# A change to a kernel

A Trainium2 kernel in Tile for eight cores. Each change is traced through the code before it is run; then its result is given, and at the end why.

## The inputs

From the reference program:

~~~python
D_MODEL = 1024
BATCH = 1
SEQ = 512
DEPTH = 2
DEC_BATCH = 1
DEC_SEQ = 512
PAST_LEN = 128
GRID_W = 64
HEAD_DIM = 64
EPS = 1e-6
ATTN_HEADS = 8
ATTN_KV_HEADS = 2
Q_BLOCK = 128
ROPE_THETA = 10000.0
GLA_HEADS = 4
GLA_RANK = 16
GLA_TAU = 16.0
GLA_CHUNK = 64
MLSTM_HEADS = 4
MLSTM_CHUNK = 64
ATTN_W = ATTN_HEADS * HEAD_DIM
KV_W = ATTN_KV_HEADS * HEAD_DIM
GLA_W = GLA_HEADS * HEAD_DIM
MLSTM_W = MLSTM_HEADS * HEAD_DIM
MIX_W = ATTN_W + GLA_W + MLSTM_W
D_FF = 2816
CONV_WIDTH = 3
IN_SPLITS = (ATTN_W, KV_W, KV_W,
             GLA_W, GLA_W, GLA_W, GLA_W, 2 * GLA_RANK,
             MLSTM_W, MLSTM_W, MLSTM_W, MLSTM_W, 4 * MLSTM_HEADS)
IN_DIM = sum(IN_SPLITS)
kernel_name = "hybrid_bidir_encoder_heads"
_drawn_inputs = setup_float32
def setup_float32(seed: int = 0) -> dict:
    key = jax.random.key(0)
    ks = jax.random.split(key, 20)
    f32 = jnp.float32
    nrm = lambda k, shape, scale: scale * jax.random.normal(k, shape, f32)
    gain = lambda k, shape: 1.0 + 0.02 * jax.random.normal(k, shape, f32)
    f_bias = jnp.linspace(3.0, 6.0, MLSTM_HEADS, dtype=f32)
    mlstm_gate_b = jnp.concatenate([nrm(ks[9], (DEPTH, 2, MLSTM_HEADS), 0.1),
                                    f_bias + nrm(ks[10], (DEPTH, 2, MLSTM_HEADS), 0.1)], axis=1)
    return {
        'x_prompt': jax.random.normal(ks[0], (BATCH, SEQ, D_MODEL), f32),
        'x_sample': jax.random.normal(ks[1], (DEC_BATCH, DEC_SEQ, D_MODEL), f32),
        'norm_mix_g': gain(ks[2], (DEPTH, D_MODEL)),
        'w_in': nrm(ks[3], (DEPTH, D_MODEL, IN_DIM), D_MODEL ** -0.5),
        'attn_qn_g': gain(ks[4], (DEPTH, HEAD_DIM)),
        'attn_kn_g': gain(ks[5], (DEPTH, HEAD_DIM)),
        'gla_gate_w2': nrm(ks[6], (DEPTH, 2, GLA_RANK, GLA_W), GLA_RANK ** -0.5),
        'gla_gate_b': nrm(ks[7], (DEPTH, 2, GLA_W), 0.1),
        'gla_norm_g': gain(ks[8], (DEPTH, HEAD_DIM)),
        'mlstm_gate_b': mlstm_gate_b,
        'mlstm_norm_g': gain(ks[11], (DEPTH, HEAD_DIM)),
        'w_out': nrm(ks[12], (DEPTH, MIX_W, D_MODEL), MIX_W ** -0.5),
        'norm_ffn_g': gain(ks[13], (DEPTH, D_MODEL)),
        'w_up': nrm(ks[14], (DEPTH, D_MODEL, 2 * D_FF), D_MODEL ** -0.5),
        'conv_w': nrm(ks[15], (DEPTH, CONV_WIDTH, 2 * D_FF), CONV_WIDTH ** -0.5),
        'conv_b': nrm(ks[16], (DEPTH, 2 * D_FF), 0.02),
        'w_down': nrm(ks[17], (DEPTH, D_FF, D_MODEL), D_FF ** -0.5),
    }
def setup_float32(seed=0):
    import zlib
    import numpy as np
    out = dict(_drawn_inputs(seed))
    spreads = {}
    factors = {'attn_qn_g': 8.0,
     'attn_kn_g': 8.0,
     'gla_gate_b': 2.803,
     'gla_norm_g': 5.219,
     'mlstm_norm_g': 3.19,
     'norm_ffn_g': 2.768,
     'conv_b': 2.809}
    for name, (base, spread) in spreads.items():
        noise = np.random.default_rng([zlib.crc32(name.encode()), seed]).standard_normal(out[name].shape)
        drawn = base * np.exp(spread * noise) if base else spread * noise
        out[name] = jnp.asarray(drawn.astype(out[name].dtype))
    for name, factor in factors.items():
        out[name] = (out[name] * factor).astype(out[name].dtype)
    return out
def setup_inputs():
    return {k: jnp.asarray(v).astype(jnp.bfloat16) for k, v in setup_float32(0).items()}
~~~

## The kernel

This version passes the check below. Parts that the changes do not touch are left out, as marked.

~~~python
import math
import numpy as np
import concourse.bass as bass
from concourse import mybir
from concourse.libnrt import PhysicalAddress, get_dma_mask_from_physical, logical_to_physical_core_id
BF = mybir.dt.bfloat16
F32 = mybir.dt.float32
F16 = mybir.dt.float16
ACT = mybir.ActivationFunctionType
OP = mybir.AluOpType
AX = mybir.AxisListType
ET = mybir.EngineType
EPS = 1e-6
NARM = 512
ds = bass.ds
def input_shard_spec():
    return {}
def _tables():
    r = np.arange(512)
    row, col = (r // 64).astype(np.float32), (r % 64).astype(np.float32)
    inv = np.power(np.float32(10000.0), -np.arange(16, dtype=np.float32) / np.float32(16)).astype(np.float32)
    ang = np.stack([row[:, None] * inv, col[:, None] * inv], axis=1)
    c, s = np.cos(ang), np.sin(ang)
    cc = np.stack([c, c], axis=2).reshape(512, 64)
    ss = np.stack([-s, s], axis=2).reshape(512, 64)
    tok = lambda a: a.reshape(4, 128, 64).transpose(1, 0, 2).reshape(128, 256)
    i = np.arange(128)
    ident = np.eye(128)
    trif = (i[:, None] <= i[None, :]).astype(np.float32)
    trib = (i[:, None] >= i[None, :]).astype(np.float32)
    lo, hi = (i <= 63).astype(np.float32)[:, None], (i > 63).astype(np.float32)[:, None]
    blo, bhi = (i < 63).astype(np.float32)[:, None], (i >= 63).astype(np.float32)[:, None]
    b16 = np.concatenate([ident, trif, trib, -np.ones((128, 128)), trif - lo, trib - bhi, hi, lo, bhi, blo], axis=1).astype(np.float16)
    sel = np.zeros((128, 2), np.float32)
    sel[0, 0] = sel[32, 1] = -1.0
    b32 = np.concatenate([ident, ident[::-1], -trif, -trib, sel], axis=1).astype(np.float32)
    return b16, b32, np.concatenate([tok(cc), tok(ss)], axis=1).astype(np.float32)
def _mates(arm, dists):
    rank = arm.logical % 8
    base = arm.logical - rank
    out = []
    for d in dists:
        lg = base + (rank ^ d)
        ph = logical_to_physical_core_id(lg, arm.node_id_4, trn_type="TRN2")
        out.append((rank ^ d, PhysicalAddress.from_phys(ph), get_dma_mask_from_physical(arm.pa.phys, ph)))
    return rank, out
def _engines(mates, n):
    taken, res = 0, []
    for _, _, m in mates:
        free = [e for e in range(16) if (m & ~taken) >> e & 1][:n]
        assert len(free) == n
        mask = sum(1 << e for e in free)
        taken |= mask
        res.append(mask)
    return res
def kernel(tc, ins, outs):
    nc = tc.nc
    V, S, P, G = nc.vector, nc.scalar, nc.tensor, nc.gpsimd
    pools = [
        tc.tile_pool(name="const", bufs=1),
        tc.tile_pool(name="wts", bufs=1),
        tc.tile_pool(name="wk", bufs=1),
        tc.tile_pool(name="ps", bufs=1, space=bass.MemoryType.PSUM),
    ]
    cp, wp, wk, pp = [p.__enter__() for p in pools]
    def mm(shape=(128, 512), dt=F32):
        return pp.tile(list(shape), dt, name="mm", tag="mm", bufs=5)
    def acc(shape=(128, 512), dt=F32):
        return pp.tile(list(shape), dt, name="acc", tag="acc", bufs=3)
    def after(a, b):
        tc.add_manual_dep(a.ins, b.ins.name, mybir.DependencyInfo(mybir.DependencyClass.Sync, mybir.DependencyReason.DATA), reason="order")
    def table(name, *prev):
        i = S.preload_act_table_set(name)
        for p in prev:
            after(i, p)
        return i
    LNEXP, SILU = "natural_log_exp_and_others", "silu_and_others"
# ... lines 78 to 80 left out
    t16, t32, trope = _tables()
    c16d, c32d = nc.inline_tensor(t16, name="tab16"), nc.inline_tensor(t32, name="tab32")
    roped = nc.inline_tensor(trope, name="tabrope")
    NC16, NC32 = t16.shape[1], t32.shape[1]
    xf = wp.tile([128, 4, 1024], BF, name="xf", tag="WD")
    for arm in tc.SwitchCoreId([ET.Activation], n=128):
        src = ins["x_prompt" if arm.logical % 8 < 4 else "x_sample"][0]
        for T in range(4):
            S.dma_start(out=xf[:, T, :], in_=src[T * 128 : T * 128 + 128, :])
    c16 = cp.tile([128, NC16], F16, name="c16")
    c32 = cp.tile([128, NC32], F32, name="c32")
    grow = cp.tile([32, 128], BF, name="grow")
# ... lines 93 to 95 left out
    W = [dict(), dict()]
    q = nc.sync
    def load_in(l, gate=None):
        d = W[l]
        win = ins["w_in"][l].rearrange("(k p) c -> p k c", p=128)
        d["F"] = wp.tile([128, 8, 384], BF, name="WF", tag="WF")
        d["T"] = wp.tile([128, 8, 512], BF, name="WT", tag="WT")
        d["G"] = wp.tile([128, 8, 16], BF, name="WG", tag="WG")
        d["3"] = wp.tile([128, 8, 36], BF, name="WF3", tag="WF3")
        out = []
        out.append(q.dma_start(out=d["3"][:, :, 0:32], in_=win[:, :, 1792:1824]))
        out.append(q.dma_start(out=d["G"][:], in_=win[:, :, 2848:2864]))
        out.append(q.dma_start(out=d["T"][:, :, 0:128], in_=win[:, :, ds(jS * 128, 128)]))
        for i, e in enumerate((512 + (jS // 2) * 64, 640 + (jS // 2) * 64)):
            out.append(q.dma_start(out=d["T"][:, :, 128 + i * 64 : 192 + i * 64], in_=win[:, :, ds(e, 64)]))
        for i, o in enumerate((1280, 1536, 2592, 2336)):
            out.append(q.dma_start(out=d["T"][:, :, 256 + i * 64 : 320 + i * 64], in_=win[:, :, ds(jS * 64 + o, 64)]))
        for i, o in ((0, 1824), (1, 2080), (2, 768), (4, 1024)):
            out.append(q.dma_start(out=d["F"][:, :, i * 64 : i * 64 + 64], in_=win[:, :, ds(jS * 64 + o, 64)]))
        return out
    def fix_in(l):
        d = W[l]
        gv = d["G"][:].rearrange("p k (g h) -> p k g h", h=4)
        V.tensor_copy(d["3"][:, :, 32:36].unsqueeze(3), gv[:, :, :, ds(jV, 1)])
        G.tensor_copy(d["F"][:, :, 192:256], d["F"][:, :, 128:192])
        G.tensor_copy(d["F"][:, :, 320:384], d["F"][:, :, 256:320])
    def load_mid(l):
        d = W[l]
        d["O"] = wp.tile([128, 8, 1024], BF, name="WO", tag="WO")
        wo = ins["w_out"][l]
        return [
            q.dma_start(out=d["O"][:, 0:8:2, :], in_=wo[0:512, :].rearrange("(s p) c -> p s c", p=128)),
            q.dma_start(out=d["O"][0:64, 1:8:2, :], in_=wo[512:768, :].rearrange("(s p) c -> p s c", p=64)),
            q.dma_start(out=d["O"][64:128, 1:8:2, :], in_=wo[768:1024, :].rearrange("(s p) c -> p s c", p=64)),
        ]
    def load_up(l):
        d = W[l]
        d["U"] = wp.tile([128, 8, 1408], BF, name="WU", tag="WU", bufs=1)
        wu = ins["w_up"][l].rearrange("(k p) c -> p k c", p=128)
        return [
            q.dma_start(out=d["U"][:, :, 0:640], in_=wu[:, :, ds(jS * 704, 640)]),
            q.dma_start(out=d["U"][:, :, 640:1280], in_=wu[:, :, ds(jS * 704 + 2816, 640)]),
            q.dma_start(out=d["U"][:, :, 1280:1344], in_=wu[:, :, ds(jS * 704 + 640, 64)]),
            q.dma_start(out=d["U"][:, :, 1344:1408], in_=wu[:, :, ds(jS * 704 + 640 + 2816, 64)]),
        ]
    def load_dn(l, part):
        d = W[l]
        wd = ins["w_down"][l]
        if part == 0:
            d["D"] = wp.tile([128, 4, 6, 1024], BF, name="WD", tag="WD", bufs=1)
        out = []
        for r in (0, 1) if part == 0 else (2, 3):
            out.append(q.dma_start(out=d["D"][:, r, 0:5, :], in_=wd[r * 704 : r * 704 + 640, :].rearrange("(c p) n -> p c n", p=128)))
        if part == 1:
            out.append(q.dma_start(out=d["D"][0:64, :, 5, :], in_=wd.rearrange("(r f) n -> f r n", r=4)[640:704, :, :]))
        return out
    load_in(0)
    w2 = [cp.tile([96, 128], BF, name=f"w2{l}") for l in range(2)]
# ... lines 154 to 158 left out
    q.dma_start(out=c32[:], in_=c32d[:, :])
    rope = wk.tile([128, 512], F32, name="rope", tag="EB")
    q.dma_start(out=rope[:], in_=roped[:, :])
    gbb = cp.tile([128, 2, 4, 4], BF, name="gbb")
# ... lines 163 to 167 left out
    nrm = cp.tile([128, 4, 2, 64], BF, name="nrm")
    for i, k in enumerate(("attn_qn_g", "attn_kn_g", "gla_norm_g", "mlstm_norm_g")):
        q.dma_start(out=nrm[:, i].rearrange("p l d -> p (l d)"), in_=ins[k][:, :].rearrange("l d -> (l d)").partition_broadcast(128))
    load_mid(0)
    cpr = wk.tile([16, 704], BF, name="cpr", tag="dcl")
    q.dma_start(out=cpr[0:12, :], in_=ins["conv_w"][:, :, :].rearrange("l w (s f) -> (l w s) f", s=2)[:, ds(jS * 704, 704)])
    q.dma_start(out=cpr[12:16, :], in_=ins["conv_b"][:, :].rearrange("l (s f) -> (l s) f", s=2)[:, ds(jS * 704, 704)])
    load_up(0)
    ident, trif, trib, neg1, RF, RB = (c16[:, i * 128 : i * 128 + 128] for i in range(6))
    uF, uB = c16[:, 768:770], c16[:, 770:772]
    cosT = rope[:, 0:256].rearrange("p (t d) -> p t d", t=4)
    sinT = rope[:, 256:512].rearrange("p (t d) -> p t d", t=4)
    id32, rev32, ntf, ntb = (c32[:, i * 128 : i * 128 + 128] for i in range(4))
    sel = c32[:, 512:514]
    eps = cp.tile([128, 1], F32, name="eps")
    V.memset(eps[:], EPS)
    ln8 = cp.tile([128, 1], F32, name="ln8")
    V.memset(ln8[:], -math.log(8.0))
    one = cp.tile([128, 1], F32, name="one")
    V.memset(one[:], 1.0)
    zero = cp.tile([128, 1], F32, name="zero")
    V.memset(zero[:], 0.0)
    identb = cp.tile([128, 128], BF, name="identb")
    V.tensor_copy(identb[:], ident)
    negf = cp.tile([128, 128], F32, name="negf")
    V.memset(negf[:], -1.0)
    cap = []
    for dr, tri in enumerate((trif, trib)):
        c_ = cp.tile([128, 128], BF, name=f"cap{dr}")
# ... lines 197 to 200 left out
    gcol = cp.tile([128, 32], F32, name="gcol")
    V.tensor_copy(gcol[:], gp_[:, 0:32])
    x = wk.tile([128, 1024], F32, name="x")
    HT = wk.tile([128, 4, 8, 128], F16, name="HT")
    AR = wk.tile([128, 4, 6, 128], F16, name="AR")
    MR = AR[:, :, 0:2, :]
    NCH = ((0, 512), (512, 256), (768, 256))
    OUT = [nc.dram_tensor(f"gath{i}", [8, 128, w], BF) for i, (_, w) in enumerate(NCH)]
    MRow = wk.tile([64, 512], F32, name="MRow")
    G.memset(MRow[:], 0.0)
    MNat = wk.tile([64, 512], F32, name="MNat")
    G.memset(MNat[:], 0.0)
    acp = wk.tile([128, 2, 4, 33], F32, name="acp")
    G.memset(acp[:], 0.0)
    ba16 = wk.tile([96, 512], F16, name="ba16")
    G.memset(ba16[:], 0.0)
    G.memset(ba16[64:65, :], 1.0)
    TK = wk.tile([128, 4, 322], F16, name="TK")
    G.memset(TK[:, :, 0:1], 1.0)
    G.memset(TK[:, :, 321:322], 1.0)
    Tb = wk.tile([128, 4, 64], BF, name="Tb")
    G.memset(Tb[:], 0.0)
    NS = 21
# ... lines 224 to 228 left out
    cc = cc_cm.__enter__()
    sems = list(cc.sems)
    def exchange(src, dst, acq):
        sem = sems.pop(0)
        for arm in tc.SwitchCoreId([ET.Pool], n=NARM):
            rank, mates = _mates(arm, range(4))
            cc.remote_dma_fused(
                [
                    bass.RemoteDMATransfer(
                        dma_engine_mask=m,
                        srcs=[src(lg & 3)],
                        dsts=[bass.Dst(dst(rank & 3), rid=pa.rid, pnc=pa.pnc, write_sem=sem.sem)],
                    )
                    for (lg, pa, _), m in zip(mates, _engines(mates, 4))
                ]
            )
        cc.wait_inc(sem, 16, acquire=[acq])
    def normed(src, rstd, gi, put, eng):
        xs = wk.tile([128, 1024], F16, name="xs", tag="xs", bufs=2)
        V.tensor_scalar(xs[:, 0:512], src[:, 0:512], rstd, None, OP.mult)
        if eng == 0:
            S.activation(xs[:, 512:1024], src[:, 512:1024], ACT.Copy, scale=rstd)
        else:
            V.tensor_scalar(xs[:, 512:1024], src[:, 512:1024], rstd, None, OP.mult)
        for h in range(2):
            tp = mm((128, 1024), F16)
            for k in range(4):
                kk = h * 4 + k
                P.transpose(tp[:, k * 128 : k * 128 + 128], xs[:, kk * 128 : kk * 128 + 128], ident)
            tv = tp[:, 0:512].rearrange("p (k t) -> p k t", k=4)
            o = put(h)
            if h == 0:
                V.tensor_tensor(o, tv, gcol[:, gi * 8 : gi * 8 + 4].unsqueeze(2).to_broadcast([128, 4, 128]), OP.mult)
            else:
                for k in range(4):
                    S.activation(o[:, k, :], tv[:, k, :], ACT.Copy, scale=gcol[:, gi * 8 + 4 + k : gi * 8 + 5 + k])
    for T in range(4):
        ss = wk.tile([128, 4], F32, name="ss", bufs=4)
        junk = wk.tile([128, 1024], BF, name="junk", tag="xs", bufs=2)
# ... lines 268 to 273 left out
    def res_norm_gather(gi, yo, first=None):
        ss = wk.tile([128, 4], F32, name="ss", bufs=4)
        junk = wk.tile([128, 1024], BF, name="junk", tag="xs", bufs=2)
        for h in range(2):
            hs = slice(h * 512, h * 512 + 512)
            V.tensor_tensor(x[:, hs], x[:, hs], yo[h][:], OP.add)
            S.activation(junk[:, hs], x[:, hs], ACT.Square, accum_out=ss[:, h : h + 1])
            if h == 0:
                V.tensor_scalar(ss[:, 0:1], ss[:, 0:1], 1.0 / 1024, EPS, OP.mult, OP.add)
        S.activation(ss[:, 2:3], ss[:, 1:2], ACT.Ln, scale=1.0 / 1024, bias=ss[:, 0:1])
        S.activation(ss[:, 3:4], ss[:, 2:3], ACT.Exp, scale=-0.5)
        hT = wk.tile([128, 8, 128], F16, name="hT", tag="eg")
        def put(h):
            return hT[:, h * 4 : h * 4 + 4, :]
        normed(x[:], ss[:, 3:4], gi, put, 0)
        for h in range(2):
            exchange(lambda lg: put(h), lambda r: HT[:, r, h * 4 : h * 4 + 4, :], HT[:, :, h * 4 : h * 4 + 4, :])
    zp = mm((128, 1024), BF)
    for c in range(6):
        n = 128 if c < 5 else 64
        P.transpose(zp[0:n, 16 + c * 16 : 32 + c * 16], cpr[0:16, c * 128 : c * 128 + n], identb[0:16, 0:16])
    cpc = cp.tile([128, 5, 16], F32, name="cpc")
    V.tensor_copy(cpc[:], zp[:, 16:96].rearrange("p (c k) -> p c k", c=5))
    cpt = cp.tile([128, 8], F32, name="cpt")
    V.tensor_copy(cpt[0:64, :], zp[0:64, 96:112:2])
    V.tensor_copy(cpt[64:128, :], zp[0:64, 97:112:2])
    gbh = cp.tile([128, 2, 4], F32, name="gbh")
    V.tensor_copy(gbh[:].unsqueeze(3), gbb[:, :, :, ds(jV, 1)])
    ropeA, ropeB = [], []
    for l in range(2):
        g3 = wk.tile([128, 3, 64], F32, name=f"g3{l}", tag=("qa", "qb")[l])
        G.tensor_scalar(g3[:, 0, :], nrm[:, 0, l, :], 0.125, None, OP.mult)
        G.tensor_scalar(g3[:, 1, :], nrm[:, 0, l, :], 0.125, None, OP.mult)
        G.tensor_copy(g3[:, 2, :], nrm[:, 1, l, :])
        A = cp.tile([128, 4, 3, 64], F16, name=f"ropeA{l}")
        B = cp.tile([128, 4, 3, 64], F16, name=f"ropeB{l}")
        for h in range(3):
            G.tensor_tensor(A[:, :, h, :], cosT, g3[:, h, :].unsqueeze(1).to_broadcast([128, 4, 64]), OP.mult)
            for hf in range(2):
# ... lines 313 to 315 left out
                G.tensor_tensor(o, s_, g_.unsqueeze(1).to_broadcast([128, 4, 2, 16]), OP.mult)
        ropeA.append(A)
        ropeB.append(B)
    def rsqrt_cols(src, n, scale, dt=F32):
        t = wk.tile([128, 16], F32, name="rsq", bufs=3)
        o = wk.tile([128, 16], dt, name=f"rso{n}", bufs=2)
        S.activation(t[:, 0:n], src, ACT.Ln, scale=scale, bias=eps[:])
        S.activation(o[:, 0:n], t[:, 0:n], ACT.Exp, scale=-0.5)
        return o[:, 0:n]
    def bc(ap, n):
        return ap.unsqueeze(ap.ndim).to_broadcast([*ap.shape, n])
    r3 = lambda ap: ap.rearrange("p (r t) -> p r t", r=4)
    def proj(out, w):
        for k in range(8):
            i = P.matmul(r3(out), lhsT=w(k), rhs=HT[:, :, k, :], start=(k == 0), stop=(k == 7))
        return i
    def layer(l):
        d = W[l]
        f3 = mm()
        proj(f3[0:36, :], lambda k: d["3"][:, k, :])
        S.copy(ba16[0:36, :], f3[0:36, :])
        gt_ = mm((128, 1024), F16)
        for T in range(4):
            P.transpose(gt_[:, T * 4 : T * 4 + 4], ba16[32:36, T * 128 : T * 128 + 128], ident[32:36, 32:36])
        zps = mm()
        for T in range(4):
            P.matmul(zps[:, T * 128 : T * 128 + 128], lhsT=ba16[0:65, T * 128 : T * 128 + 128], rhs=w2[l][0:65, :], start=True, stop=True)
        gt = wk.tile([128, 4, 4], F32, name="gt")
        V.tensor_tensor(gt[:], gt_[:, 0:16].rearrange("p (t g) -> p t g", t=4), gbh[:, l, :].unsqueeze(1).to_broadcast([128, 4, 4]), OP.add)
        fp = wk.tile([128, 4, 2], F32, name="fp")
# ... lines 346 to 348 left out
        lf = wk.tile([128, 2, 4], F32, name="lf")
        V.scalar_tensor_tensor(lf[:].rearrange("p d t -> p t d"), gt[:, :, 2:4], 0.0, fp[:], OP.min, OP.subtract)
        cps = mm()
        for dr in range(2):
            o = dr * 4
            P.matmul(cps[:, o : o + 4], lhsT=(ntf, ntb)[dr], rhs=lf[:, dr, :], start=(dr == 0), stop=False)
            for T in (0, 1, 2) if dr == 0 else (1, 2, 3):
                a, b = (T + 1, 4) if dr == 0 else (0, T)
                P.matmul(cps[:, o + a : o + b], lhsT=negf[:], rhs=lf[:, dr, T : T + 1].to_broadcast([128, b - a]), start=False, stop=(dr == 1 and T == 3))
        nF = wk.tile([128, 8], F32, name="nF")
        V.tensor_tensor(acp[:, 0, :, 0], gt[:, :, 0], cps[:, 0:4], OP.add)
        V.tensor_tensor(acp[:, 1, :, 32], gt[:, :, 1], cps[:, 4:8], OP.add)
        V.tensor_copy(nF[:], cps[:, 0:8])
        arow = mm()
        for T in range(4):
            cs = slice(T * 128, T * 128 + 128)
            P.matmul(arow[0:33, cs], lhsT=acp[:, 0, T, :], rhs=id32, start=True, stop=False)
            P.matmul(arow[0:33, cs], lhsT=acp[:, 1, 3 - T, :], rhs=rev32, start=False, stop=True)
        V.tensor_tensor_scan(MRow[0:33, :], arow[0:33, :], zero[0:33, :].to_broadcast([33, 512]), 0.0, OP.max, OP.max)
        S.copy(MNat[32:33, :], MRow[32:33, ::-1])
        mrow = (MRow[0:1, :], MNat[32:33, :])
        lp = wk.tile([128, 512], F32, name="lp")
        ls = wk.tile([128, 4, 128], F16, name="ls")
# ... lines 372 to 375 left out
        QK = wk.tile([128, 4, 192], F16, name="QK")
        sq = wk.tile([128, 4, 192], F16, name="sq")
        ssq = wk.tile([128, 4, 3], F32, name="ssq")
        qa = wk.tile([128, 4, 192], F16, name="qa")
        qb = wk.tile([128, 4, 192], F16, name="qb")
        qr = wk.tile([128, 4, 256], F16, name="qr")
        A2, B2 = ropeA[l][:].rearrange("p t h d -> p t (h d)"), ropeB[l][:].rearrange("p t h d -> p t (h d)")
        h3 = lambda ap: ap.rearrange("p t (h d) -> p t h d", d=64)
        for T in range(4):
# ... lines 385 to 404 left out
        mq = wk.tile([64, 512], F16, name="mq")
        mk = wk.tile([64, 512], F16, name="mk")
# ... lines 407 to 416 left out
        dcl = wk.tile([128, 512], F32, name="dcl")
        V.tensor_scalar(dcl[:], dps[:], 640.0, -640.0, OP.min, OP.max)
        w8 = wk.tile([128, 4, 2], F32, name="w8")
        wd3 = wk.tile([128, 3], F32, name="wd3")
# ... lines 421 to 423 left out
        E1 = wk.tile([128, 512], F32, name="EA")
        E2 = wk.tile([128, 512], F32, name="EB")
        S.activation(E2[:], dcl[:], ACT.Exp, scale=-1.0 / 16)
        S.activation(E1[:], dcl[:], ACT.Exp, scale=1.0 / 16, bias=ln8[:])
        gk_ = mm()
        last_in = proj(gk_[:], lambda k: d["F"][:, k, 256:384])
        gq_ = mm()
        last_in = proj(gq_[:], lambda k: d["F"][:, k, 128:256])
        qe = wk.tile([128, 512], BF, name="qe")
        ke = wk.tile([128, 512], BF, name="ke")
        V.tensor_tensor(ke[:], gk_[:], E2[:], OP.mult)
        V.tensor_tensor(qe[:], gq_[:], E1[:], OP.mult)
        qT = wk.tile([128, 512], F16, name="qT")
        kT = wk.tile([128, 512], F16, name="kT")
        tpq = mm((128, 1024), F16)
        for T in range(4):
# ... lines 440 to 443 left out
        mx = wk.tile([128, 2, 4], F32, name="mx")
        dg = [wk.tile([128, 4, 128], BF, name=f"dg{h}", tag=f"dg{h}") for h in range(2)]
        for h in range(2):
            for T in range(4):
# ... lines 448 to 451 left out
                V.tensor_scalar(dg[h][:, T, :], identb[:], mx[:, h, T : T + 1], None, OP.mult)
        mps = mm()
        for dr in range(2):
            for T in range(4):
                P.matmul(mps[:, dr * 4 + T : dr * 4 + T + 1], lhsT=(MRow, MNat)[dr][0:33, T * 128 : T * 128 + 128], rhs=sel[0:33, dr : dr + 1], start=True, stop=True)
        emn = wk.tile([128, 2, 4], F32, name="emn")
        emf = emn[:].rearrange("p d t -> p (d t)")
        V.tensor_tensor(emf, nF[:], mps[:, 0:8], OP.add)
        S.activation(emf, emf, ACT.Exp)
        Es = []
        for dr in range(2):
            xp_ = mm()
            P.matmul(xp_[:], lhsT=negf[dr * 32 : dr * 32 + 1, :], rhs=mrow[dr], start=True, stop=True)
            xd_ = mm()
            P.matmul(xd_[:], lhsT=negf[dr * 32 : dr * 32 + 1, :], rhs=mrow[dr], start=True, stop=False)
            P.matmul(r3(xd_[:]), lhsT=identb[:], rhs=cap[dr][:].unsqueeze(1).to_broadcast([128, 4, 128]), start=False, stop=True)
            e_ = wk.tile([128, 4, 512], F16, name=f"E{dr}")
            bias = lambda s: acp[:, dr, s, dr * 32 : dr * 32 + 1]
            for s in range(4):
                lo, hi = (s * 128 + 128, 512) if dr == 0 else (0, s * 128)
                if hi > lo:
                    S.activation(e_[:, s, lo:hi], xp_[:, lo:hi], ACT.Exp, bias=bias(s))
            for s in range(4):
                cs = slice(s * 128, s * 128 + 128)
                S.activation(e_[:, s, cs], xd_[:, cs], ACT.Exp, bias=bias(s))
            Es.append(e_)
# ... lines 478 to 483 left out
        MX = wk.tile([128, 4, 256], F16, name="MX")
        for h in range(2):
            pT = []
            for s in range(4):
# ... lines 488 to 490 left out
                P.matmul(sp[:], lhsT=neg1, rhs=dg[h][:].rearrange("p t k -> p (t k)"), start=False, stop=True)
                p_ = wk.tile([128, 512], F16, name="pT", tag="pT", bufs=8)
# ... lines 493 to 498 left out
            rc = wk.tile([128, 4], F32, name="rc", bufs=2)
            V.reciprocal(rc[:], op_[:, :, 0])
            V.tensor_tensor(MX[:, :, h * 64 : h * 64 + 64], op_[:, :, 1:65], bc(rc[:], 64), OP.mult)
        def send_mixed(i):
            mt = mm((128, 1024), F16)
            MXT = wk.tile([128, 4, 128], F16, name="MXT", bufs=2)
            for T in range(4):
                P.transpose(mt[:, T * 128 : T * 128 + 128], MX[:, T, i * 128 : i * 128 + 128], ident)
            V.tensor_copy(MXT[:].rearrange("p t k -> p (t k)"), mt[:, 0:512])
            exchange(lambda lg: MXT[:, lg, :], lambda r: MR[:, r, i, :], MR[:, :, i, :])
# ... lines 509 to 511 left out
        ks = wk.tile([128, 4, 128], BF, name="ks")
# ... lines 513 to 517 left out
        for dr in range(2):
# ... lines 519 to 521 left out
            st = wk.tile([128, 2, 64], F32, name=f"st{dr}")
            V.tensor_scalar(Tb[o, n(1), :], gv[o, n(0), :], w(0), None, OP.mult)
            g1 = wk.tile([128, 3, 64], F32, name=f"gc{dr}")
# ... lines 525 to 531 left out
        for dr, tri in enumerate((trif, trib)):
# ... lines 533 to 537 left out
            a_ = wk.tile([128, 4, 128], BF, name=f"am{dr}")
# ... lines 539 to 546 left out
        eg = wk.tile([128, 4, 128], F32, name="eg", tag="eg")
        gc = wk.tile([128, 4, 128], F16, name="gc")
# ... lines 549 to 552 left out
        gg = wk.tile([128, 4, 64], F32, name="gg")
        G.tensor_tensor(gg[:], gc[:, :, 0:64], nrm[:, 2, l, :].unsqueeze(1).to_broadcast([128, 4, 64]), OP.mult)
        G.tensor_tensor(gg[:], gg[:], eg[:, :, 0:64], OP.mult)
        def headnorm(src, mul, out):
            s2 = wk.tile([128, 4, 64], F32, name="s2", bufs=2)
            s4 = wk.tile([128, 4], F32, name="s4", bufs=2)
            S.activation(s2[:], src, ACT.Square)
            V.tensor_reduce(s4[:], s2[:], AX.X, OP.add)
            r4 = rsqrt_cols(s4[:], 4, 1.0 / 64)
            V.tensor_tensor(s2[:], src, bc(r4, 64), OP.mult)
            V.tensor_tensor(out, s2[:], mul, OP.mult)
        headnorm(go[:], gg[:], MX[:, :, 128:192])
        hf = wk.tile([128, 4, 64], F32, name="hf", tag="dg0")
        hsum = wk.tile([128, 4, 64], F32, name="hsum", tag="dg1")
        for dr in range(2):
# ... lines 568 to 572 left out
            dn = wk.tile([128, 4], F32, name="dn", bufs=2)
# ... lines 574 to 591 left out
        def up(c0, pw):
            u = mm()
            i = proj(u[:], lambda k: d["U"][:, k, c0 : c0 + 128])
            y = wk.tile([128, 512], F16, name="y", tag="pT", bufs=8)
            S.activation(y[:], u[:], ACT.Identity, scale=pw(1), bias=pw(3))
            V.scalar_tensor_tensor(y[:, 1:512], u[:, 0:511], pw(0), y[:, 1:512], OP.mult, OP.add)
            V.scalar_tensor_tensor(y[:, 0:511], u[:, 1:512], pw(2), y[:, 0:511], OP.mult, OP.add)
            return y, i
        def par(c, s):
            def f(i):
                k = l * 6 + i * 2 + s if i < 3 else 12 + l * 2 + s
                return cpc[:, c, k : k + 1]
            return f
        def part(i):
            k = l * 3 + i if i < 3 else 6 + l
            return cpt[:, k : k + 1]
        marks = []
        for c in range(6):
            if c % 2 == 0:
                AT = wk.tile([128, 4, 2, 128], F16, name="AT", tag=("lp", "dcl", "EA")[c // 2])
# ... lines 612 to 617 left out
            else:
                yg, i = up(1280, part)
                yv = wk.tile([64, 512], F16, name="yvt", tag="pT", bufs=8)
# ... lines 621 to 623 left out
            sg = wk.tile([128, 512], F16, name="sg", tag="pT", bufs=8)
# ... lines 625 to 632 left out
            if c == 0:
                first = load_dn(l, 1)
                after(first[0], i)
                if l == 0:
                    load_in(1)
        if l == 0:
            table(LNEXP, silu)
        order = [(r, c) for c in range(6) for r in range(4)]
        def down(i, out, c0, w):
            r, c = order[i]
            n = 128 if c < 5 else 64
            return P.matmul(out, lhsT=AR[0:n, r, c, :], rhs=d["D"][0:n, r, c, c0 : c0 + w], start=(i == 0), stop=(i == len(order) - 1))
        if l == 0:
# ... lines 646 to 651 left out
            o_ = load_mid(1)
            after(o_[0], mark)
# ... lines 654 to 656 left out
        for ci, (c0, w) in enumerate(NCH):
# ... lines 658 to 660 left out
            xo = wk.tile([128, 512], BF, name="xo", bufs=3)
# ... lines 662 to 679 left out
    fin = []
    load_dn(0, 0)
    layer(0)
    ups = load_up(1)
    load_dn(1, 0)
    layer(1)
    with tc.If(nc.partition_id() == 0):
        for ci, (c0, w) in enumerate(NCH):
            cc.wait_inc(fin[ci], 64, acquire=[OUT[ci][:]])
            for b in range(2):
                nc.sync.dma_start(
# ... lines 691 to 696 left out
~~~

## The check

Each version is built for the chip and then run in the instruction-level simulator with its race detector on. The run must end, and the outputs must be finite and agree with the reference within bounds. A version can fail by a data race, a semaphore race, a deadlock, NaN or inf, wrong values, a read of memory that it has not written, or a refusal by the build. The simulator fills memory that was never written with NaN and refuses most reads of bytes that still belong to an earlier tile. Tile gives a tile its slot at its first write; tiles of one tag take their slots in the order in which the code first writes them, while other ready work may be reordered; a deadlock over slots is found when the kernel is built. The race detector takes semaphore waits and drains, with what follows from them, as order. Queue order serves between TensorE's matmuls and transposes, except in the row-tile case below; on another engine it does not order a compute instruction's write after an earlier compute instruction's read, whatever the distance. It also counts as data races, when nothing orders them, two engines on one PSUM bank and 32-partition quadrant, reads included; two matmuls from different row tiles of one tiling mode into one bank and quadrant; and two Pool instructions in which different Q7 cores both read or both write the same 16 partitions, the cores being counted from each operand's start partition. A wait on an engine's compute instruction covers its earlier compute instructions. Most reads of SBUF or PSUM bytes last written under another tensor's name are refused, padding included.

## Change 1, to the kernel above

~~~diff
--- before.py
+++ after.py
@@ -30,11 +30,8 @@
     trib = (i[:, None] >= i[None, :]).astype(np.float32)
     lo, hi = (i <= 63).astype(np.float32)[:, None], (i > 63).astype(np.float32)[:, None]
     blo, bhi = (i < 63).astype(np.float32)[:, None], (i >= 63).astype(np.float32)[:, None]
-    b16 = np.concatenate([ident, trif, trib, -np.ones((128, 128)), trif - lo, trib - bhi, hi, lo, bhi, blo], axis=1).astype(np.float16)
-    sel = np.zeros((128, 2), np.float32)
-    sel[0, 0] = sel[32, 1] = -1.0
-    b32 = np.concatenate([ident, ident[::-1], -trif, -trib, sel], axis=1).astype(np.float32)
-    return b16, b32, np.concatenate([tok(cc), tok(ss)], axis=1).astype(np.float32)
+    b16 = np.concatenate([ident, trif, trib, np.ones((128, 128)), trif - lo, trib - bhi, hi, lo, bhi, blo, ident[::-1]], axis=1).astype(np.float16)
+    return b16, np.concatenate([tok(cc), tok(ss)], axis=1).astype(np.float32)
 def _mates(arm, dists):
     rank = arm.logical % 8
     base = arm.logical - rank
@@ -69,6 +66,9 @@
         return pp.tile(list(shape), dt, name="acc", tag="acc", bufs=3)
     def after(a, b):
         tc.add_manual_dep(a.ins, b.ins.name, mybir.DependencyInfo(mybir.DependencyClass.Sync, mybir.DependencyReason.DATA), reason="order")
+    def gate(dmas, b):
+        for i in dmas:
+            after(i, b)
     def table(name, *prev):
         i = S.preload_act_table_set(name)
         for p in prev:
@@ -78,17 +78,16 @@
     table(LNEXP)
     jS = nc.sync.snap(nc.sync.partition_id() % 4)
     jV = nc.vector.snap(nc.vector.partition_id() % 4)
-    t16, t32, trope = _tables()
-    c16d, c32d = nc.inline_tensor(t16, name="tab16"), nc.inline_tensor(t32, name="tab32")
+    t16, trope = _tables()
+    c16d = nc.inline_tensor(t16, name="tab16")
     roped = nc.inline_tensor(trope, name="tabrope")
-    NC16, NC32 = t16.shape[1], t32.shape[1]
+    NC16 = t16.shape[1]
     xf = wp.tile([128, 4, 1024], BF, name="xf", tag="WD")
     for arm in tc.SwitchCoreId([ET.Activation], n=128):
         src = ins["x_prompt" if arm.logical % 8 < 4 else "x_sample"][0]
         for T in range(4):
             S.dma_start(out=xf[:, T, :], in_=src[T * 128 : T * 128 + 128, :])
     c16 = cp.tile([128, NC16], F16, name="c16")
-    c32 = cp.tile([128, NC32], F32, name="c32")
     grow = cp.tile([32, 128], BF, name="grow")
     nc.sync.dma_start(out=grow[0:16, :], in_=ins["norm_mix_g"][:, :].rearrange("l (k p) -> (l k) p", p=128))
     nc.sync.dma_start(out=grow[16:32, :], in_=ins["norm_ffn_g"][:, :].rearrange("l (k p) -> (l k) p", p=128))
@@ -98,7 +97,7 @@
     def load_in(l, gate=None):
         d = W[l]
         win = ins["w_in"][l].rearrange("(k p) c -> p k c", p=128)
-        d["F"] = wp.tile([128, 8, 384], BF, name="WF", tag="WF")
+        d["F"] = wp.tile([128, 8, 256], BF, name="WF", tag="WF")
         d["T"] = wp.tile([128, 8, 512], BF, name="WT", tag="WT")
         d["G"] = wp.tile([128, 8, 16], BF, name="WG", tag="WG")
         d["3"] = wp.tile([128, 8, 36], BF, name="WF3", tag="WF3")
@@ -110,15 +109,13 @@
             out.append(q.dma_start(out=d["T"][:, :, 128 + i * 64 : 192 + i * 64], in_=win[:, :, ds(e, 64)]))
         for i, o in enumerate((1280, 1536, 2592, 2336)):
             out.append(q.dma_start(out=d["T"][:, :, 256 + i * 64 : 320 + i * 64], in_=win[:, :, ds(jS * 64 + o, 64)]))
-        for i, o in ((0, 1824), (1, 2080), (2, 768), (4, 1024)):
+        for i, o in ((0, 1824), (1, 2080), (2, 768), (3, 1024)):
             out.append(q.dma_start(out=d["F"][:, :, i * 64 : i * 64 + 64], in_=win[:, :, ds(jS * 64 + o, 64)]))
         return out
     def fix_in(l):
         d = W[l]
         gv = d["G"][:].rearrange("p k (g h) -> p k g h", h=4)
         V.tensor_copy(d["3"][:, :, 32:36].unsqueeze(3), gv[:, :, :, ds(jV, 1)])
-        G.tensor_copy(d["F"][:, :, 192:256], d["F"][:, :, 128:192])
-        G.tensor_copy(d["F"][:, :, 320:384], d["F"][:, :, 256:320])
     def load_mid(l):
         d = W[l]
         d["O"] = wp.tile([128, 8, 1024], BF, name="WO", tag="WO")
@@ -156,7 +153,6 @@
         for n in range(2):
             q.dma_start(out=w2[l][16 * n : 16 * n + 16, n * 64 : n * 64 + 64], in_=ins["gla_gate_w2"][l, n, :, ds(jS * 64, 64)])
             q.dma_start(out=w2[l][64:65, n * 64 : n * 64 + 64], in_=ins["gla_gate_b"][l, n : n + 1, ds(jS * 64, 64)])
-    q.dma_start(out=c32[:], in_=c32d[:, :])
     rope = wk.tile([128, 512], F32, name="rope", tag="EB")
     q.dma_start(out=rope[:], in_=roped[:, :])
     gbb = cp.tile([128, 2, 4, 4], BF, name="gbb")
@@ -169,16 +165,15 @@
     for i, k in enumerate(("attn_qn_g", "attn_kn_g", "gla_norm_g", "mlstm_norm_g")):
         q.dma_start(out=nrm[:, i].rearrange("p l d -> p (l d)"), in_=ins[k][:, :].rearrange("l d -> (l d)").partition_broadcast(128))
     load_mid(0)
-    cpr = wk.tile([16, 704], BF, name="cpr", tag="dcl")
+    cpr = cp.tile([16, 704], BF, name="cpr")
     q.dma_start(out=cpr[0:12, :], in_=ins["conv_w"][:, :, :].rearrange("l w (s f) -> (l w s) f", s=2)[:, ds(jS * 704, 704)])
     q.dma_start(out=cpr[12:16, :], in_=ins["conv_b"][:, :].rearrange("l (s f) -> (l s) f", s=2)[:, ds(jS * 704, 704)])
     load_up(0)
-    ident, trif, trib, neg1, RF, RB = (c16[:, i * 128 : i * 128 + 128] for i in range(6))
+    ident, trif, trib, ones16, RF, RB = (c16[:, i * 128 : i * 128 + 128] for i in range(6))
     uF, uB = c16[:, 768:770], c16[:, 770:772]
     cosT = rope[:, 0:256].rearrange("p (t d) -> p t d", t=4)
     sinT = rope[:, 256:512].rearrange("p (t d) -> p t d", t=4)
-    id32, rev32, ntf, ntb = (c32[:, i * 128 : i * 128 + 128] for i in range(4))
-    sel = c32[:, 512:514]
+    rev16 = c16[:, 772:900]
     eps = cp.tile([128, 1], F32, name="eps")
     V.memset(eps[:], EPS)
     ln8 = cp.tile([128, 1], F32, name="ln8")
@@ -189,8 +184,13 @@
     V.memset(zero[:], 0.0)
     identb = cp.tile([128, 128], BF, name="identb")
     V.tensor_copy(identb[:], ident)
-    negf = cp.tile([128, 128], F32, name="negf")
-    V.memset(negf[:], -1.0)
+    sel = cp.tile([128, 2], BF, name="sel")
+    V.memset(sel[:], 0.0)
+    nsel = [cp.tile([128, 128], BF, name=f"nsel{dr}") for dr in range(2)]
+    for dr in range(2):
+        V.memset(sel[dr * 32 : dr * 32 + 1, dr : dr + 1], 1.0)
+        V.memset(nsel[dr][:], 0.0)
+        V.memset(nsel[dr][dr * 32 : dr * 32 + 1, :], -1.0)
     cap = []
     for dr, tri in enumerate((trif, trib)):
         c_ = cp.tile([128, 128], BF, name=f"cap{dr}")
@@ -206,12 +206,12 @@
     MR = AR[:, :, 0:2, :]
     NCH = ((0, 512), (512, 256), (768, 256))
     OUT = [nc.dram_tensor(f"gath{i}", [8, 128, w], BF) for i, (_, w) in enumerate(NCH)]
-    MRow = wk.tile([64, 512], F32, name="MRow")
+    MRow = wk.tile([128, 512], BF, name="MRow")
+    MNat = wk.tile([128, 512], BF, name="MNat")
+    acp = wk.tile([128, 2, 4, 33], BF, name="acp")
+    G.memset(acp[:], 0.0)
     G.memset(MRow[:], 0.0)
-    MNat = wk.tile([64, 512], F32, name="MNat")
     G.memset(MNat[:], 0.0)
-    acp = wk.tile([128, 2, 4, 33], F32, name="acp")
-    G.memset(acp[:], 0.0)
     ba16 = wk.tile([96, 512], F16, name="ba16")
     G.memset(ba16[:], 0.0)
     G.memset(ba16[64:65, :], 1.0)
@@ -288,34 +288,37 @@
         normed(x[:], ss[:, 3:4], gi, put, 0)
         for h in range(2):
             exchange(lambda lg: put(h), lambda r: HT[:, r, h * 4 : h * 4 + 4, :], HT[:, :, h * 4 : h * 4 + 4, :])
-    zp = mm((128, 1024), BF)
-    for c in range(6):
-        n = 128 if c < 5 else 64
-        P.transpose(zp[0:n, 16 + c * 16 : 32 + c * 16], cpr[0:16, c * 128 : c * 128 + n], identb[0:16, 0:16])
-    cpc = cp.tile([128, 5, 16], F32, name="cpc")
-    V.tensor_copy(cpc[:], zp[:, 16:96].rearrange("p (c k) -> p c k", c=5))
-    cpt = cp.tile([128, 8], F32, name="cpt")
-    V.tensor_copy(cpt[0:64, :], zp[0:64, 96:112:2])
-    V.tensor_copy(cpt[64:128, :], zp[0:64, 97:112:2])
     gbh = cp.tile([128, 2, 4], F32, name="gbh")
     V.tensor_copy(gbh[:].unsqueeze(3), gbb[:, :, :, ds(jV, 1)])
     ropeA, ropeB = [], []
     for l in range(2):
+        R = V if l == 0 else G
         g3 = wk.tile([128, 3, 64], F32, name=f"g3{l}", tag=("qa", "qb")[l])
-        G.tensor_scalar(g3[:, 0, :], nrm[:, 0, l, :], 0.125, None, OP.mult)
-        G.tensor_scalar(g3[:, 1, :], nrm[:, 0, l, :], 0.125, None, OP.mult)
-        G.tensor_copy(g3[:, 2, :], nrm[:, 1, l, :])
+        R.tensor_scalar(g3[:, 0, :], nrm[:, 0, l, :], 0.125, None, OP.mult)
+        R.tensor_scalar(g3[:, 1, :], nrm[:, 0, l, :], 0.125, None, OP.mult)
+        R.tensor_copy(g3[:, 2, :], nrm[:, 1, l, :])
         A = cp.tile([128, 4, 3, 64], F16, name=f"ropeA{l}")
         B = cp.tile([128, 4, 3, 64], F16, name=f"ropeB{l}")
         for h in range(3):
-            G.tensor_tensor(A[:, :, h, :], cosT, g3[:, h, :].unsqueeze(1).to_broadcast([128, 4, 64]), OP.mult)
+            R.tensor_tensor(A[:, :, h, :], cosT, g3[:, h, :].unsqueeze(1).to_broadcast([128, 4, 64]), OP.mult)
             for hf in range(2):
                 o = B[:, :, h, :].rearrange("p t (a e f) -> p t a e f", a=2, e=2)[:, :, :, hf, :]
                 s_ = sinT.rearrange("p t (a e f) -> p t a e f", a=2, e=2)[:, :, :, hf, :]
                 g_ = g3[:, h, :].rearrange("p (a e f) -> p a e f", a=2, e=2)[:, :, 1 - hf, :]
-                G.tensor_tensor(o, s_, g_.unsqueeze(1).to_broadcast([128, 4, 2, 16]), OP.mult)
+                R.tensor_tensor(o, s_, g_.unsqueeze(1).to_broadcast([128, 4, 2, 16]), OP.mult)
         ropeA.append(A)
         ropeB.append(B)
+    def conv_params():
+        zp = mm((128, 1024), BF)
+        for c in range(6):
+            n = 128 if c < 5 else 64
+            P.transpose(zp[0:n, 16 + c * 16 : 32 + c * 16], cpr[0:16, c * 128 : c * 128 + n], identb[0:16, 0:16])
+        cpc = cp.tile([128, 5, 16], F32, name="cpc")
+        V.tensor_copy(cpc[:], zp[:, 16:96].rearrange("p (c k) -> p c k", c=5))
+        cpt = cp.tile([128, 8], F32, name="cpt")
+        V.tensor_copy(cpt[0:64, :], zp[0:64, 96:112:2])
+        V.tensor_copy(cpt[64:128, :], zp[0:64, 97:112:2])
+        return cpc, cpt
     def rsqrt_cols(src, n, scale, dt=F32):
         t = wk.tile([128, 16], F32, name="rsq", bufs=3)
         o = wk.tile([128, 16], dt, name=f"rso{n}", bufs=2)
@@ -332,7 +335,9 @@
     def layer(l):
         d = W[l]
         f3 = mm()
-        proj(f3[0:36, :], lambda k: d["3"][:, k, :])
+        start = proj(f3[0:36, :], lambda k: d["3"][:, k, :])
+        if l == 1:
+            gate(load_up(1) + load_dn(1, 0), start)
         S.copy(ba16[0:36, :], f3[0:36, :])
         gt_ = mm((128, 1024), F16)
         for T in range(4):
@@ -346,27 +351,28 @@
         S.activation(fp[:], gt[:, :, 2:4], ACT.Abs)
         S.activation(fp[:], fp[:], ACT.Exp, scale=-1.0)
         S.activation(fp[:], fp[:], ACT.Ln, bias=one[:])
-        lf = wk.tile([128, 2, 4], F32, name="lf")
+        lf = wk.tile([128, 2, 4], F16, name="lf")
         V.scalar_tensor_tensor(lf[:].rearrange("p d t -> p t d"), gt[:, :, 2:4], 0.0, fp[:], OP.min, OP.subtract)
         cps = mm()
         for dr in range(2):
             o = dr * 4
-            P.matmul(cps[:, o : o + 4], lhsT=(ntf, ntb)[dr], rhs=lf[:, dr, :], start=(dr == 0), stop=False)
+            P.matmul(cps[:, o : o + 4], lhsT=(trif, trib)[dr], rhs=lf[:, dr, :], start=(dr == 0), stop=False)
             for T in (0, 1, 2) if dr == 0 else (1, 2, 3):
                 a, b = (T + 1, 4) if dr == 0 else (0, T)
-                P.matmul(cps[:, o + a : o + b], lhsT=negf[:], rhs=lf[:, dr, T : T + 1].to_broadcast([128, b - a]), start=False, stop=(dr == 1 and T == 3))
-        nF = wk.tile([128, 8], F32, name="nF")
-        V.tensor_tensor(acp[:, 0, :, 0], gt[:, :, 0], cps[:, 0:4], OP.add)
-        V.tensor_tensor(acp[:, 1, :, 32], gt[:, :, 1], cps[:, 4:8], OP.add)
-        V.tensor_copy(nF[:], cps[:, 0:8])
+                P.matmul(cps[:, o + a : o + b], lhsT=ones16, rhs=lf[:, dr, T : T + 1].to_broadcast([128, b - a]), start=False, stop=(dr == 1 and T == 3))
+        Fc = wk.tile([128, 2, 4], F32, name="Fc")
+        acol = wk.tile([128, 2, 4], F32, name="acol")
+        V.tensor_copy(Fc[:].rearrange("p d t -> p (d t)"), cps[:, 0:8])
+        V.tensor_tensor(acol[:], gt[:, :, 0:2].rearrange("p t d -> p d t"), Fc[:], OP.subtract)
+        V.tensor_copy(acp[:, 0, :, 0], acol[:, 0, :])
+        V.tensor_copy(acp[:, 1, :, 32], acol[:, 1, :])
         arow = mm()
         for T in range(4):
             cs = slice(T * 128, T * 128 + 128)
-            P.matmul(arow[0:33, cs], lhsT=acp[:, 0, T, :], rhs=id32, start=True, stop=False)
-            P.matmul(arow[0:33, cs], lhsT=acp[:, 1, 3 - T, :], rhs=rev32, start=False, stop=True)
+            P.matmul(arow[0:33, cs], lhsT=acp[:, 0, T, :], rhs=ident, start=True, stop=False)
+            P.matmul(arow[0:33, cs], lhsT=acp[:, 1, 3 - T, :], rhs=rev16, start=False, stop=True)
         V.tensor_tensor_scan(MRow[0:33, :], arow[0:33, :], zero[0:33, :].to_broadcast([33, 512]), 0.0, OP.max, OP.max)
         S.copy(MNat[32:33, :], MRow[32:33, ::-1])
-        mrow = (MRow[0:1, :], MNat[32:33, :])
         lp = wk.tile([128, 512], F32, name="lp")
         ls = wk.tile([128, 4, 128], F16, name="ls")
         S.activation(lp[:], zps[:], ACT.Abs)
@@ -421,18 +427,46 @@
         V.tensor_copy(w8[:].rearrange("p c e -> p (c e)"), wps[:, 0:8])
         V.tensor_tensor(wd3[:], w8[:, 0:3, 0], w8[:, 1:4, 1], OP.add)
         S.activation(wd3[:], wd3[:], ACT.Exp, scale=1.0 / 16)
-        E1 = wk.tile([128, 512], F32, name="EA")
-        E2 = wk.tile([128, 512], F32, name="EB")
-        S.activation(E2[:], dcl[:], ACT.Exp, scale=-1.0 / 16)
-        S.activation(E1[:], dcl[:], ACT.Exp, scale=1.0 / 16, bias=ln8[:])
-        gk_ = mm()
-        last_in = proj(gk_[:], lambda k: d["F"][:, k, 256:384])
-        gq_ = mm()
-        last_in = proj(gq_[:], lambda k: d["F"][:, k, 128:256])
+        EA = wk.tile([128, 512], F32, name="EA")
+        EB = wk.tile([128, 512], F32, name="EB")
+        S.activation(EB[:], dcl[:], ACT.Exp, scale=-1.0 / 16)
+        S.activation(EA[:], dcl[:], ACT.Exp, scale=1.0 / 16, bias=ln8[:])
+        f1 = mm()
+        last_in = proj(f1[:], lambda k: d["F"][:, k, 128:256])
+        gq2 = wk.tile([128, 512], F16, name="gq2", tag="sq")
+        gk2 = wk.tile([128, 512], F16, name="gk2", tag="qb")
+        for o in (0, 64):
+            S.copy(gk2[o : o + 64, :], f1[64:128, :])
+            S.copy(gq2[o : o + 64, :], f1[0:64, :])
         qe = wk.tile([128, 512], BF, name="qe")
         ke = wk.tile([128, 512], BF, name="ke")
-        V.tensor_tensor(ke[:], gk_[:], E2[:], OP.mult)
-        V.tensor_tensor(qe[:], gq_[:], E1[:], OP.mult)
+        V.tensor_tensor(ke[:], gk2[:], EB[:], OP.mult)
+        V.tensor_tensor(qe[:], gq2[:], EA[:], OP.mult)
+        mps = mm()
+        for dr in range(2):
+            for T in range(4):
+                P.matmul(mps[:, dr * 4 + T : dr * 4 + T + 1], lhsT=(MRow, MNat)[dr][:, T * 128 : T * 128 + 128], rhs=sel[:, dr : dr + 1], start=True, stop=True)
+        emn = wk.tile([128, 2, 4], F32, name="emn")
+        emf = emn[:].rearrange("p d t -> p (d t)")
+        V.tensor_tensor(emf, Fc[:].rearrange("p d t -> p (d t)"), mps[:, 0:8], OP.add)
+        S.activation(emf, emf, ACT.Exp, scale=-1.0)
+        Es = []
+        for dr in range(2):
+            xp_ = mm()
+            P.matmul(xp_[:], lhsT=nsel[dr][:], rhs=(MRow, MNat)[dr][:], start=True, stop=True)
+            xd_ = mm()
+            P.matmul(xd_[:], lhsT=nsel[dr][:], rhs=(MRow, MNat)[dr][:], start=True, stop=False)
+            P.matmul(r3(xd_[:]), lhsT=identb[:], rhs=cap[dr][:].unsqueeze(1).to_broadcast([128, 4, 128]), start=False, stop=True)
+            e_ = wk.tile([128, 4, 512], F16, name=f"E{dr}")
+            bias = lambda s: acol[:, dr, s : s + 1]
+            for s in range(4):
+                lo, hi = (s * 128 + 128, 512) if dr == 0 else (0, s * 128)
+                if hi > lo:
+                    S.activation(e_[:, s, lo:hi], xp_[:, lo:hi], ACT.Exp, bias=bias(s))
+            for s in range(4):
+                cs = slice(s * 128, s * 128 + 128)
+                S.activation(e_[:, s, cs], xd_[:, cs], ACT.Exp, bias=bias(s))
+            Es.append(e_)
         qT = wk.tile([128, 512], F16, name="qT")
         kT = wk.tile([128, 512], F16, name="kT")
         tpq = mm((128, 1024), F16)
@@ -449,32 +483,7 @@
                 sp = mm()
                 P.matmul(sp[:], lhsT=qT[hs, T * 128 : T * 128 + 128], rhs=kT[hs, :], start=True, stop=True)
                 V.reduce_max(mx[:, h, T : T + 1], sp[:], axis=AX.X)
-                V.tensor_scalar(dg[h][:, T, :], identb[:], mx[:, h, T : T + 1], None, OP.mult)
-        mps = mm()
-        for dr in range(2):
-            for T in range(4):
-                P.matmul(mps[:, dr * 4 + T : dr * 4 + T + 1], lhsT=(MRow, MNat)[dr][0:33, T * 128 : T * 128 + 128], rhs=sel[0:33, dr : dr + 1], start=True, stop=True)
-        emn = wk.tile([128, 2, 4], F32, name="emn")
-        emf = emn[:].rearrange("p d t -> p (d t)")
-        V.tensor_tensor(emf, nF[:], mps[:, 0:8], OP.add)
-        S.activation(emf, emf, ACT.Exp)
-        Es = []
-        for dr in range(2):
-            xp_ = mm()
-            P.matmul(xp_[:], lhsT=negf[dr * 32 : dr * 32 + 1, :], rhs=mrow[dr], start=True, stop=True)
-            xd_ = mm()
-            P.matmul(xd_[:], lhsT=negf[dr * 32 : dr * 32 + 1, :], rhs=mrow[dr], start=True, stop=False)
-            P.matmul(r3(xd_[:]), lhsT=identb[:], rhs=cap[dr][:].unsqueeze(1).to_broadcast([128, 4, 128]), start=False, stop=True)
-            e_ = wk.tile([128, 4, 512], F16, name=f"E{dr}")
-            bias = lambda s: acp[:, dr, s, dr * 32 : dr * 32 + 1]
-            for s in range(4):
-                lo, hi = (s * 128 + 128, 512) if dr == 0 else (0, s * 128)
-                if hi > lo:
-                    S.activation(e_[:, s, lo:hi], xp_[:, lo:hi], ACT.Exp, bias=bias(s))
-            for s in range(4):
-                cs = slice(s * 128, s * 128 + 128)
-                S.activation(e_[:, s, cs], xd_[:, cs], ACT.Exp, bias=bias(s))
-            Es.append(e_)
+                V.tensor_scalar(dg[h][:, T, :], identb[:], mx[:, h, T : T + 1], -1.0, OP.mult, OP.mult)
         for s in range(4):
             sp = mm()
             P.matmul(sp[:], lhsT=mk[:, s * 128 : s * 128 + 128], rhs=mq[:], start=True, stop=True)
@@ -488,7 +497,7 @@
                 hs = slice(h * 64, h * 64 + 64)
                 sp = mm()
                 P.matmul(sp[:], lhsT=kT[hs, s * 128 : s * 128 + 128], rhs=qT[hs, :], start=True, stop=False)
-                P.matmul(sp[:], lhsT=neg1, rhs=dg[h][:].rearrange("p t k -> p (t k)"), start=False, stop=True)
+                P.matmul(sp[:], lhsT=ones16, rhs=dg[h][:].rearrange("p t k -> p (t k)"), start=False, stop=True)
                 p_ = wk.tile([128, 512], F16, name="pT", tag="pT", bufs=8)
                 S.activation(p_[:], sp[:], ACT.Exp)
                 pT.append(p_)
@@ -589,6 +598,9 @@
                 for s in range(4):
                     P.matmul(yo[n][:], lhsT=MR[:, s, i, :], rhs=d["O"][:, s * 2 + i, n * 512 : n * 512 + 512], start=(i == 0 and s == 0), stop=(i == 1 and s == 3))
         res_norm_gather(2 + l, yo)
+        if l == 0:
+            convp.extend(conv_params())
+        cpc, cpt = convp
         def up(c0, pw):
             u = mm()
             i = proj(u[:], lambda k: d["U"][:, k, c0 : c0 + 128])
@@ -631,10 +643,9 @@
                     AR[:, :, c - 1 : c + 1, :],
                 )
             if c == 0:
-                first = load_dn(l, 1)
-                after(first[0], i)
-                if l == 0:
-                    load_in(1)
+                gate(load_dn(l, 1), i)
+            if c == 2 and l == 0:
+                gate(load_in(1), i)
         if l == 0:
             table(LNEXP, silu)
         order = [(r, c) for c in range(6) for r in range(4)]
@@ -649,8 +660,7 @@
                     m = down(i, yd[h][:], h * 512, 512)
                 if i == 16:
                     mark = m
-            o_ = load_mid(1)
-            after(o_[0], mark)
+            gate(load_mid(1), mark)
             fix_in(1)
             res_norm_gather(1, yd)
             return
@@ -677,11 +687,9 @@
                         )
                     ]
                 )
-    fin = []
+    fin, convp = [], []
     load_dn(0, 0)
     layer(0)
-    ups = load_up(1)
-    load_dn(1, 0)
     layer(1)
     with tc.If(nc.partition_id() == 0):
         for ci, (c0, w) in enumerate(NCH):
~~~

### Trace

**Step 1. The hunks, in order.**
- `_tables`: drops `b32`. The fp16 table gets `+np.ones` and `ident[::-1]`.
- New `gate`. `c32`/`c32d` go.
- `load_in`: `d["F"]` narrows to 256 columns, with gk at slot 3. `fix_in` loses two Pool copies.
- `cpr` moves from tag `dcl` to the const pool.
- `sel` and `nsel` (BF) replace `negf` and the fp32 `sel`.
- `MRow`, `MNat`, `acp` become BF, the first two on 128 partitions.
- Rope tables for l=0 go to Vector. `conv_params` becomes a function, called in layer 0.
- Layer: `start` gates `load_up(1)+load_dn(1,0)`. `lf` is F16; `Fc`, `acol` are new; `cps` changes sign.
- `f1` replaces `gk_`/`gq_`, with `gq2` (tag `sq`) and `gk2` (tag `qb`). The `mps`/`Es` block moves up. `dg` is negated.
- DMA gates widen, and `load_in(1)` moves to c == 2.

**Step 2. Table offsets.** Six 128-column blocks end at 768, and `hi, lo, bhi, blo` fill 768–771. `ident[::-1]` fills 772–899. `rev16 = c16[:, 772:900]` fits, and `NC16` follows `t16.shape[1]`.

**Step 3. Signs of the gate path.** Previously `cps` held −F, through `-trif` and −1. Now it holds +F, through `trif` and `ones16`.
Then `acol = gt - Fc` equals the former `gt + cps`. `gt[:, :, 0:2].rearrange("p t d -> p d t")` gives [128,2,4], the shape of `Fc`.
`emn` was exp(−F − M), with `sel` = −1. Now `sel` = 1 gives F + M, and `scale=-1.0` negates it. Equal.
In `cps`, only dr=0's first matmul has `start`. For dr=1 the first write finds clear bits in columns 4–7 and overwrites. For dr=0, T=0 adds into 1:4, T=2 into 3:4; for dr=1, T=3 adds into 4:7. These are the former ranges.

**Step 4. Does bf16 `MRow` give wrong values?** M is a running maximum of bf16-rounded a, while `acol` used as bias is fp32.
`xp_`, `xd_` and `mps` all read the same stored `MRow`/`MNat`. The weights are exp(a − M) and the floor is exp(−F − M). One factor exp(−M) multiplies numerator, denominator and floor, so it divides out.
With forget biases of 3 to 6, a stays within some tens, so rounding is of order 0.1 and an exponential exceeds 1 slightly; fp16 `e_` holds that. `lf` in fp16 has relative error near 2^-11, small after 512 sums. The question closes on `P.matmul(xp_[:], lhsT=nsel[dr][:], rhs=(MRow, MNat)[dr][:], ...)`, which uses the same M as `mps`.

**Step 5. Full-height operands.** The `mps` and `xp_` matmuls now contract 128 rows. Are rows 33–127 written?
`G.memset(MRow[:], 0.0)` and the one for `MNat` cover all 128. The scan rewrites 0:33; rows 1–31 get max(0, 0) = 0, because those columns of `acp` are zero.
`nsel[0]` has −1 in row 0, `nsel[1]` in row 32, so `xp_` is −MRow[0] or −MNat[32]. `sel` is zeroed, then set at (0,0) and (32,1). No unwritten byte is read.
`arow`: each T's `start` clears the bank's bits, yet its own second matmul follows directly, so no open group is hurt.
Operands mix bf16 with fp16, as `neg1` with `dg` did. The scan's bf16 output is a max, not a sum, so rounding does not accumulate; the Trainium skill does not say what a builder checks on it.

**Step 6. `f1`.** Columns 128:192 of `F` are gq (768), 192:256 gk (1024). `f1` rows 0–63 are gq, 64–127 gk.
For o=0: `gk2[0:64]` from `f1[64:128]`, `gq2[0:64]` from `f1[0:64]`. For o=64 the upper halves follow. Both tiles are complete and equal the former duplicated projections.
ScalarE may read PSUM, and a 64-partition start shift of this kind is already made by `cpt[64:128, :]` on Vector. The later products read two SBUF inputs, both from partition 0, so the two-quadrant Vector hang does not arise.

**Step 7. Can the shared tags deadlock?** Tag `qb` sees `g31`, `qb`, `gk2`, then layer 1's `qb`, `gk2`. Tag `sq` sees `sq`, `gq2`, and again. The printed uses of `sq` and `qb` lie before `gq2` and `gk2`; their bodies (385 to 404) are left out.
Tag `EB`: `rope` is read by Vector and Pool builders, none of which waits on layer 0. Tag `dcl` only loses `cpr`. Sizes: 1024 bytes against 1536, no growth.
PSUM tag `mm`, five slots: `f1`, `mps`, `xp_`, `xd_`, `xp_`, `xd_`, `tpq`. The sixth needs one of the earlier slots released, such as that of `f1`, which its four copies do; the seventh needs one more, such as that of `mps`, released by the `emf` add. No reader there waits on a later `mm` tile.

**Step 8. DMA gates.** `after(i, b)` makes the DMA wait on the matmul. `load_dn(0,1)` waits on up c=0, which needs `U`, queued earlier. `load_in(1)` waits on c=2, needing the same `U`. `load_mid(1)` waits on `down` i=16, which needs both parts of `D`, queued before it.
In layer 1, `load_up(1)` and `load_dn(1,0)` wait on `start`, which needs `d["3"]` from `load_in(1)` and `fix_in(1)`. All are earlier in code, so the gates by themselves make no cycle. The parameter `gate=None` of `load_in` shadows the function but is not called.

**Step 9. `conv_params`.** `zp` columns 16–95 are written on all 128 rows by c=0..4, columns 96–111 on rows 0–63 by c=5; the reads match exactly. `cpr` is now untagged const memory and lives long enough. `convp` is filled in layer 0 and reused in layer 1; `fin, convp = [], []` precedes `layer(0)`.

**Step 10. Remote writes into `HT`.** A mate's next write to `HT` follows receipt of this core's `send_mixed` data. Does `f1`'s read of `HT` precede that? `f1` feeds `gk2`, `ke`, and the GLA part of `MX`, which is sent. `start`'s read feeds the gates likewise. The order holds as dataflow.

**Step 11. Engines and space.** Vector's rope operands have at most three free dims, as in [128,4,2,16], all in SBUF from partition 0. Pool memsets of the resized tiles start at partition 0. `c32`, `F`, `MRow`, `MNat`, `acp` shrink by more than `cpr` and 256 table bytes add.
A left-out line naming `negf`, `neg1`, `c32` or `E1` would break; none is printed.

**Step 12. Forecast.** No printed line yields a fault. The riskiest new access is the 128-row read of `MRow`/`MNat`, closed by the full memsets; the bf16 stabiliser closes because every user reads the same stored M. The version should pass, with leftover risk in unseen lines and the bf16 scan output.

Verdict before the run: it passes the check (chance of passing: 84 in 100).

### Result

The version passed the check.

## Why change 1 passed

A near version deadlocked:

~~~text
concourse.bass_interp.DeadlockException: Deadlock detected!
Tile dcl_1022 (needed by I-1023, InstTensorScalarPtr from kernel.py::424) is waiting for a slot of tag 'dcl' (without tag= or offset=, a tile's tag is its name) of pool 'wk' (bufs=1); all of that tag's slots are held by cpr_672.
If the tiles on a line above must be live at the same time, raise bufs= for their tag or give some of them another tag.
Core 0, ins I-1031, InstActivation from kernel.py::432 deadlocked waiting for instruction I-1023, InstTensorScalarPtr from kernel.py::424 to complete in instruction I-1031
[cut]
~~~

From that version to this one:

~~~diff
--- before.py
+++ after.py
@@ -166,5 +166,5 @@
         q.dma_start(out=nrm[:, i].rearrange("p l d -> p (l d)"), in_=ins[k][:, :].rearrange("l d -> (l d)").partition_broadcast(128))
     load_mid(0)
-    cpr = wk.tile([16, 704], BF, name="cpr", tag="dcl")
+    cpr = cp.tile([16, 704], BF, name="cpr")
     q.dma_start(out=cpr[0:12, :], in_=ins["conv_w"][:, :, :].rearrange("l w (s f) -> (l w s) f", s=2)[:, ds(jS * 704, 704)])
     q.dma_start(out=cpr[12:16, :], in_=ins["conv_b"][:, :].rearrange("l (s f) -> (l s) f", s=2)[:, ds(jS * 704, 704)])
~~~

The place where it could most easily have broken is the life of `cpr`. The change moves its readers, the six `P.transpose(zp[...], cpr[...], ...)`, into `conv_params()`, called in layer 0 after `res_norm_gather(2 + l, yo)`. Layer 0 writes `dcl` well before that. The line that keeps it right is `cpr = cp.tile([16, 704], BF, name="cpr")`, which gives `cpr` a slot of its own.

The near version kept `tag="dcl"` in `wk` with one buffer. Its message names `dcl_1022` waiting for a slot that `cpr_672` holds, and an activation waiting behind that write.

The rest of the cycle is likely this. `cpr` is released only after the transposes write `zp`. `zp` is an `mm` tile, and tiles of one tag are first written in code order, so it follows layer 0's earlier `mm` tiles. Some of those, such as the `mt` that transposes the GLA columns of `MX`, need `ke` and `qe` through lines left out, hence `EB` and `EA`, hence `dcl`.

In the kernel before the change `cpr` also had `tag="dcl"`, but its transposes stood ahead of `layer(0)`, so the slot came free first.

The deciding rule, one slot held until its last reader, comes from the message and the stated slot order.

On a chip. No chip run of this version is shown, and a pass in the simulator leaves that open.

The trace in hindsight. Step 9 decided it: "`cpr` is now untagged const memory and lives long enough". It did not say that the old tag would have deadlocked, and step 7's "Tag `dcl` only loses `cpr`" passed over the same point.

Step 6 is false in "equal the former duplicated projections": `gq2` and `gk2` are F16 tiles, so they are rounded copies of the fp32 `f1`. The pass shows that the rounding stays within the check.

The other numbers recount correctly. Step 7 rested partly on lines 385 to 404, step 4 on the unseen use of `emn`, and step 8 on the unseen `up` calls at c = 0 and c = 2. The pass settles the doubts over the bf16 scan output and over unseen uses of removed names.

To carry over. When a change moves a tile's last reader to a later point, list every tile that shares its tag and check whether any of them is first written before that reader, and whether the reader in turn depends on that write, slot order of its output tag included.
